# A change to a kernel

A Trainium2 kernel in raw Bass. Each change is traced through the code before it is run; then its result is given, and at the end why.

## The inputs

From the reference program:

~~~python
D_MODEL = 2048
BATCH = 1
SEQ = 256
DEPTH = 1
GDN_HEADS = 8
GDN_HEAD_DIM = 128
GDN_WIDTH = GDN_HEADS * GDN_HEAD_DIM
GDN_CONV = 4
GDN_CHUNK = 64
MOBA_HEADS = 8
MOBA_HEAD_DIM = 128
MOBA_WIDTH = MOBA_HEADS * MOBA_HEAD_DIM
MOBA_BLOCK = 256
MOBA_TOPK = 3
MOBA_QBLOCK = 64
ROPE_THETA = 500000.0
ROPE_DIM = MOBA_HEAD_DIM // 4
D_FF = 5632
FFN_CONV = 3
NORM_EPS = 1e-6
NEG_INF = -1e30
IN_SPLITS = (3 * GDN_WIDTH, GDN_HEADS, GDN_HEADS, GDN_WIDTH, 3 * MOBA_WIDTH, D_MODEL, D_MODEL)
IN_DIM = sum(IN_SPLITS)
MIX_WIDTH = D_MODEL
POOL_WIDTH = MIX_WIDTH // 2
RWKV_WIDTH = MIX_WIDTH - POOL_WIDTH
POOL_WINDOWS = (2, 4, 8, 16)
N_POOL_GROUPS = len(POOL_WINDOWS)
POOL_GROUP = POOL_WIDTH // N_POOL_GROUPS
HEAD_SIZE = 64
N_RWKV_HEADS = RWKV_WIDTH // HEAD_SIZE
D_DECAY_LORA = 64
D_AAA_LORA = 64
D_MV_LORA = 32
D_GATE_LORA = 160
D_FF_2 = 4 * D_MODEL
D_PLE = 256
GN_EPS = 64e-5
SHIFT_WIDTH = 3 * RWKV_WIDTH + D_DECAY_LORA + D_AAA_LORA + D_GATE_LORA
def setup_inputs(seed=0):
    out = dict(first_inputs(seed))
    for name, value in second_inputs(seed + 1).items():
        if name != "x":
            out[name + "_2"] = value
    return out
def setup_inputs(seed=0):
    import zlib
    import numpy as np
    out = dict(_drawn_inputs(seed))
    spreads = {}
    factors = {'ln1': 3.78,
     'gdn_norm': 6.972,
     'ln2': 3.351,
     'ffn_conv_bias': 6.657,
     'attn_norm_2': 3.914,
     'k_k_2': 59.2,
     'k_a_2': 3.153,
     'gn_g_2': 60.472,
     'gn_b_2': 63.992,
     'mlp_norm_2': 12.21,
     'ple_norm_2': 200.0,
     'final_norm_2': 21.348,
     'pool_scale_2': 3.318,
     'p_2': 8.0,
     'w_ple_gate_2': 8.0,
     'w_ple_proj_2': 8.0}
    for name, (base, spread) in spreads.items():
        noise = np.random.default_rng([zlib.crc32(name.encode()), seed]).standard_normal(out[name].shape)
        drawn = base * np.exp(spread * noise) if base else spread * noise
        out[name] = jnp.asarray(drawn.astype(out[name].dtype))
    for name, factor in factors.items():
        out[name] = (out[name] * factor).astype(out[name].dtype)
    return out
~~~

## The kernel

This version passes the check below. Parts that the changes do not touch are left out, as marked.

~~~python
import math
from contextlib import ExitStack
import numpy as np
import concourse.bass as bass
from concourse import mybir
F = mybir.dt.float32
FR = mybir.dt.float32r
I32 = mybir.dt.int32
ALU = mybir.AluOpType
ACT = mybir.ActivationFunctionType
AX = mybir.AxisListType
T = 256
D = 2048
# ... lines 14 to 34 left out
def constants():
# ... lines 36 to 54 left out
        same = (i[:, None] // (2 * b)) == (i[None, :] // (2 * b))
# ... lines 56 to 68 left out
    osel = np.zeros((128, 32))
    osel[:, 0:2] = 1.0
    put("osel", osel)
    hsel = np.zeros((128, 128))
# ... lines 73 to 84 left out
class Queue:
# ... lines 86 to 92 left out
    def wait(self, *tokens):
        for tok in tokens:
            if tok is None:
                continue
            sem, v = tok
            if self.seen.get(id(sem), 0) < v:
                self.seen[id(sem)] = v
                self.ops.append((sem, v))
                self.t = max(self.t, Queue.when(tok) + HOP)
    def do(self, fn, *tokens, chain=True, sig=True, cost=0.3):
        self.wait(*tokens)
        if chain:
            self.wait((self.sem, self.n) if self.n else None)
        self.ops.append((fn, self.sem if sig else None))
        self.t += cost
        if sig:
            return self.mark()
        return None
# ... lines 111 to 114 left out
    def dma(self, fn, sem, *tokens):
        self.wait(*tokens)
# ... lines 117 to 141 left out
NR = 3
NS = 4
def build(nc, io):
    with ExitStack() as ctx:
# ... lines 146 to 152 left out
        raw = sb("raw", [128, NR, 1024])
        shi = sb("shi", [128, NS, 1024], FR)
        slo = sb("slo", [128, NS, 1024], FR)
        at = nc.sbuf_base
# ... lines 157 to 163 left out
        AR = 21804
        rb = sb("rb", [128, T])[:, :]
        ar = sb("ar", [128, AR])
        psm = ctx.enter_context(nc.psum_tensor("psm", [128, 2, 1024], F))
        psb = ctx.enter_context(nc.psum_tensor("psb", [128, 4, 512], F))
        PE, V, A, P, SP = [Queue(sem(n), tail) for n, tail in
                           (("s_pe", PE_TAIL), ("s_v", 0.0), ("s_a", 0.0), ("s_p", 0.0), ("s_sp", 0.0))]
        s_raw = [sem(f"s_raw{i}") for i in range(NR)]
# ... lines 172 to 175 left out
        def C(name, a=0, n=None):
            s, k = CON[name]
            return con[:, s + a:s + a + (k - a if n is None else n)]
# ... lines 179 to 194 left out
        def gplan(key, w, row0, col0, ncols, nk, kc=2):
            tiles = [(w, row0 + 128 * k, kc, col0, ncols) for k in range(0, nk, kc)]
            plan.append((key, tiles))
        for g in range(6):
            gplan("moba", w_in, 0, 4112 + 512 * g, 512, 16)
        gplan("bd", w_in, 0, 3072, 16, 16, kc=16)
# ... lines 201 to 240 left out
            gplan("pg", io["w_ple_gate_2"][0], 0, 512 * g, 512, 16)
        tiles = [t for _, ts in plan for t in ts]
        def issue(j):
            w, r, kc, c, n = tiles[j]
            dst = raw[:, j % NR, 0:kc * n].rearrange("p (k n) -> p k n", k=kc)
            src = w[r:r + 128 * kc, c:c + n].rearrange("(k p) n -> p k n", p=128)
            SP.dma(lambda e: e.dma_start(dst, src), s_raw[j % NR], lo_tok.get(j - NR))
            begin = max(Queue.when(lo_tok.get(j - NR)) + 1.4, dma_free[0])
# ... lines 249 to 264 stand in the diff
        banks = [Bank(psb[:, i, :]) for i in range(4)]
        nb = [0]
        def bank():
            idle = [b for b in banks if not b.busy]
            b = min(idle, key=lambda b: max([Queue.when(t) for t in b.free], default=0.0))
            b.busy = True
            return b
        bgs = [[], [], []]
# ... lines 273 to 277 left out
        def bg_step(w):
            th = bgs[w]
            try:
                toks = next(th[0])
            except StopIteration:
                th.pop(0)
# ... lines 284 to 287 left out
        def bg_ready(until=0.0):
            asked = set()
            while True:
                lanes = [w for w in LANES if bgs[w] and w not in asked and due[w] <= max(PE.t, until)]
# ... lines 292 to 297 left out
        def fg_step():
            while fgs:
# ... lines 300 to 304 left out
        def fg_drain():
            while fgs:
                fg_step()
        def bg_until(done):
            while not done():
                lanes = [w for w in LANES if bgs[w]]
# ... lines 311 to 314 left out
        def bg_drain():
            bg_until(lambda: not any(bgs))
        def mm3(out, wh, wl, ah, al, nat, start, stop):
            ops = ((wh, ah), (wh, al), (wl, ah)) if not nat else ((ah, wh), (ah, wl), (al, wh))
            for i, (l, r) in enumerate(ops):
                PE.do(lambda e, l=l, r=r, st=(start and i == 0), sp=(stop and i == 2):
                      e.matmul(out, l, r, start=st, stop=sp, skip_group_check=True),
                      sig=False, chain=False, cost=0.0134 + 0.4167e-3 * r.shape[-1])
        def group(key, act, epi, needs=(), nat=False, fg=1):
            gkey, ts = plan[cur[0]]
            assert gkey == key, (gkey, key)
            cur[0] += 1
            nb[0] += 1
            slot = slots[nb[0] % 2]
            PE.wait(*needs)
            nk = sum(t[2] for t in ts)
# ... lines 331 to 338 stand in the diff
                sh = shi[:, j % NS, 0:kc * n].rearrange("p (k n) -> p k n", k=kc)
                sl = slo[:, j % NS, 0:kc * n].rearrange("p (k n) -> p k n", k=kc)
                for q in range(kc):
                    ah, al = act(k)
                    first, last = k == 0, k == nk - 1
                    if nat:
                        for t in range(2):
                            mm3(slot.ap[:, 512 * t:512 * t + n], sh[:, q, :], sl[:, q, :],
                                ah[:, 128 * t:128 * t + 128], al[:, 128 * t:128 * t + 128], True, first, last)
                    else:
                        for f in range((n + 127) // 128):
                            m = min(128, n - 128 * f)
                            mm3(slot.ap[0:m, 256 * f:256 * f + 256], sh[:, q, 128 * f:128 * f + m],
                                sl[:, q, 128 * f:128 * f + m], ah, al, False, first and f % 2 == 0, last)
                            if q < kc - 1 or f < (n + 127) // 128 - 1:
                                bg_ready()
                    k += 1
                fn, _ = PE.ops[-1]
# ... lines 357 to 364 stand in the diff
        def mms(lst, *tokens):
            PE.wait(*tokens)
            for i, (o, l, r, st, sp) in enumerate(lst):
                tok = PE.do(lambda e, o=o, l=l, r=r, st=st, sp=sp:
                            e.matmul(o, l, r, start=st, stop=sp, skip_group_check=True),
                            sig=(i == len(lst) - 1), chain=False,
                            cost=2 * max(0.112, 0.005 + 0.8334e-3 * columns(r)))
            return tok
        def trs(lst, *tokens):
            PE.wait(*tokens)
            for i, (o, a) in enumerate(lst):
                tok = PE.do(lambda e, o=o, a=a: e.transpose(o, a, C("ident")),
                            sig=(i == len(lst) - 1), chain=False, cost=0.112)
            return tok
        table = [None]
        def acost(ap, fn=ACT.Copy):
            own = {ACT.Sqrt: 1, ACT.Sin: 2, ACT.Ln: 3, ACT.Exp: 0, ACT.Tanh: 0}.get(fn, table[0])
# ... lines 382 to 386 left out
        def act(out, in_, fn, *tokens, scale=1.0, **kw):
            return A.do(lambda e: e.activation(out, in_, fn, scale=scale, **kw), *tokens, cost=acost(out, fn))
        def tt(out, a, b, op, *tokens, q=None):
            return (q or V).do(lambda e: e.tensor_tensor(out, a, b, op), *tokens, cost=vcost(out, q))
        def ts(out, a, s1, s2, o1, o2, *tokens, q=None):
            if o2 is None:
                return (q or V).do(lambda e: e.tensor_scalar(out, a, s1, None, o1), *tokens, cost=vcost(out, q))
            return (q or V).do(lambda e: e.tensor_scalar(out, a, s1, s2, o1, o2), *tokens, cost=vcost(out, q))
        def stt(out, a, s, b, o1, o2, *tokens):
            return V.do(lambda e: e.scalar_tensor_tensor(out, a, s, b, o1, o2), *tokens, cost=vcost(out))
        def rec(o, *tokens):
            return V.do(lambda e: e.reciprocal(o, o), *tokens, cost=0.16 + 6.3e-3 * columns(o))
        def hilo(h, l, src, *tokens, scale=1.0):
            ta = A.do(lambda e: e.activation(h, src, ACT.Copy, scale=scale), *tokens, cost=acost(h))
            if scale == 1.0:
                return V.do(lambda e: e.tensor_tensor(l, src, h.bitcast(F), ALU.subtract), ta, *tokens,
                            cost=vcost(l))
            return V.do(lambda e: e.scalar_tensor_tensor(l, src, scale, h.bitcast(F), ALU.mult, ALU.subtract),
                        ta, *tokens, cost=vcost(l))
# ... lines 406 to 408 left out
        for f in range(4):
            t_x.append(load(x[:, 4 * f:4 * f + 4, :], io["xt"][:, 4 * f:4 * f + 4, :]))
            if f < NR:
                issue(f)
        t_con = load(con[:, :], io["consts"])
        class Norm:
            def __init__(self, wname, ready, first=None, place=None, into=None):
                self.w, self.first, self.n, self.ready = wname, first, 0, ready
                self.h, self.l = into or (gh, gl)
                top = ar[:, AR - 3072:AR]
# ... lines 419 to 422 left out
                self.sq = self.sqs[0]
                self.toks, self.tp, self.rb = {}, [None, None], None
            def split(self, f, tok):
                for k in range(4 * f, 4 * f + 4):
                    ta = act(self.h[:, k, :], x[:, k, :], ACT.Copy, tok, *self.ready, scale=W(self.w, k, 1))
                for k in range(4 * f, 4 * f + 4):
                    self.toks[f] = stt(self.l[:, k, :], x[:, k, :], W(self.w, k, 1), self.h[:, k, :].bitcast(F),
                                       ALU.mult, ALU.subtract, ta)
            def squares(self, f, tok):
                for i in range(2 if self.first else 1):
# ... lines 433 to 435 left out
                    if i == 0:
                        ta = act(o, x[:, 4 * f:4 * f + 4, :].rearrange("p a b -> p (a b)"), ACT.Square, tok,
                                 self.tp[0], *self.ready)
                    else:
                        for k in range(4 * f, 4 * f + 4):
                            ta = act(o[:, 256 * (k % 4):256 * (k % 4) + 256], x[:, k, :], ACT.Square, tok,
                                     self.tp[1], scale=W(self.first, k, 1))
# ... lines 443 to 447 left out
            def part(self, f, tok):
                def first():
                    self.split(f, tok)
                    yield
                fgs.insert(0, first())
                fgs.append(self.squares(f, tok))
                if f == 3:
                    bgs[2].append(self.finish())
            def finish(self):
                while self.n < 4:
                    yield
                yield [t for t in self.tp if t]
                b = bank()
                n = 2 if self.first else 1
# ... lines 462 to 478 stand in the diff
                    self.r1 = r1
                b.free = (tv,)
                self.rb = tv
                yield ()
        hn = [None]
        def act_h(k):
            PE.wait(hn[0].toks[k // 4])
            return hn[0].h[:, k, :], hn[0].l[:, k, :]
        def need_rb():
            while hn[0].rb is None:
# ... lines 489 to 492 left out
        def in_rms(dst, ps, tp, *tokens):
            need_rb()
            return tt(dst, ps.rearrange("p (a b) -> p a b", a=4), bc(rb, 4), ALU.mult, tp, *tokens)
        class Al:
            def __init__(self, at=0):
                self.at = at
            def __call__(self, n, *shape):
                a = ar[:, self.at:self.at + n]
# ... lines 501 to 521 left out
        class Inv:
# ... lines 523 to 531 left out
            def run(self, mt, t_mt, inv_free, flat):
# ... lines 533 to 535 left out
                b = bank()
                m4 = b.ap.rearrange("p (m t n) -> p m t n", m=2, t=2)
                tp = trs([(m4[:, m // 2, m % 2, :], mt[:, m, :]) for m in range(4)], t_mt, *b.free)
                for t in range(2):
                    tt(SR[:, 1 - t, 1, :, :], mp[:, :, t, :], bc(C("nm0t"), 2), ALU.mult, t_mt, *inv_free, q=P)
                for t in range(2):
                    tq = tt(SR[:, t, 1, :, :], SR[:, t, 1, :, :], bc(C("ident"), 2), ALU.add, q=P)
                tt(L, mp[:, :, 0, :], m4[:, :, 1, :], ALU.add, tp, *inv_free)
                for t in range(2):
                    tv = tt(SR[:, t, 0, :, :], m4[:, :, t, :], bc(C("nm0"), 2), ALU.mult)
                b.free = (tv,)
                for t in range(2):
                    t_X = tt(SR[:, t, 0, :, :], SR[:, t, 0, :, :], bc(C("ident"), 2), ALU.add)
# ... lines 549 to 551 left out
                t_R = act(like(flat, 2), self.view(1, 2), ACT.Copy, t_X, tq)
                yield (t_X, tq)
                for l in range(6):
                    s = 2 << l
                    b = bank()
                    tp = mms([(like(b.ap[:, 128 * m:128 * m + 128], s), L[:, m, :], self.view(0, s, m), m == 0, True)
                              for m in range(2)], t_X, tq, *b.free)
                    tv = tt(Y, b.ap[:, 0:256].rearrange("p (a b) -> p a b", a=2), bc(C("lv", 128 * l, 128), 2),
# ... lines 560 to 562 left out
                    b, b2 = bank(), bank()
                    tp = mms([(b.ap[:, 128 * m:128 * m + 128], R[:, m, :], Y[:, m, :], m == 0, True)
                              for m in range(2)], tv, t_R, *b.free)
                    tp2 = mms([(b2.ap[:, 128 * m:128 * m + 128], Y[:, m, :], R[:, m, :], m == 0, True)
# ... lines 567 to 575 left out
                    if l < 5:
                        t_R = act(like(flat, 2 * s), self.view(1, 2 * s), ACT.Copy, toks[1])
                    yield (t_X,) if l < 5 else toks[1:]
                self.tok = toks[1]
        V.wait(t_par)
        A.wait(t_par)
        al = Al()
        gq, gk, gv = al(2048, 8), al(2048, 8), al(2048, 8)
        mbase = al.at
        mq, mk, mv = al(2048, 8), al(2048, 8), al(2048, 2)
        tbase = al.at
        al2 = Al(mbase)
        sz, mg = al2(2048, 8), al2(4096, 16)
        bd = al(32, 2)
        ls = al(160)
        wbase = al.at
# ... lines 592 to 599 stand in the diff
                yield from nm.squares(f, t_x[f])
            yield (t_con,)
            for q in (PE, V, A, P):
                q.wait(t_con)
            yield from nm.finish()
        bgs[2].append(first_norm())
        al = Al(wbase)
        rope_c, rope_s = al(256), al(256)
# ... lines 608 to 614 left out
        def sincos(out, quarter):
            V.do(lambda e: e.tensor_scalar(tmpa, ang, 1.0 / TWO_PI, quarter, ALU.mult, ALU.add))
            V.do(lambda e: e.tensor_scalar(tmpa, tmpa, MAGIC, None, ALU.add))
            V.do(lambda e: e.tensor_scalar(tmpa, tmpa, -MAGIC, None, ALU.add))
            V.do(lambda e: e.scalar_tensor_tensor(out, tmpa, -P1, ang, ALU.mult, ALU.add))
            V.do(lambda e: e.scalar_tensor_tensor(out, tmpa, -P2, out, ALU.mult, ALU.add))
            V.do(lambda e: e.scalar_tensor_tensor(out, tmpa, -P3, out, ALU.mult, ALU.add))
            V.do(lambda e: e.tensor_scalar(out, out, quarter * TWO_PI, 3.1415925, ALU.add, ALU.min))
            tv = V.do(lambda e: e.tensor_scalar(out, out, -3.1415925, None, ALU.max))
            return act(out, out, ACT.Sin, tv)
        tt_ = {}
        def tables():
            tt_["conv"] = ts(W("conv"), W("conv"), 0.5, None, ALU.mult, None)
            V.do(lambda e: e.tensor_copy(ang, posi.bitcast(I32)), t_pos)
            V.do(lambda e: e.tensor_scalar(ang, ang, C("invf"), None, ALU.mult))
# ... lines 630 to 632 left out
            yield (nm.rb,)
            b = bank()
            tp = trs([(b.ap[:, 128 * t:128 * t + 128], rb[:, 128 * t:128 * t + 128]) for t in range(2)],
                     nm.rb, *b.free)
            src = b.ap[:, 0:256].rearrange("p (a b) -> p a b", a=2)[:, :, 0]
            tt_["rbn"] = b_t = V.do(lambda e: e.tensor_copy(rbn, src), tp)
            b.free = (b_t,)
            yield ()
        bgs[2].append(tables())
# ... lines 642 to 649 left out
        def epi_v(g):
            def epi(ps, tp):
                bg_until(lambda: "rbn" in tt_)
                for t in range(2):
                    tok = act(mv[:, t, 512 * g:512 * g + 512], ps[:, 512 * t:512 * t + 512], ACT.Copy, tp, tt_["rbn"],
                              scale=rbn[:, t:t + 1])
# ... lines 656 to 658 left out
        hl_f, hh_f = lf[:, 0:2048], hf[:, 0:2048]
        mt0 = al.at
        mtmp = Al(mt0)
        bdr = ar[:, mt0 + 2192:mt0 + 2448]
# ... lines 663 to 667 left out
        def rope():
            while "rope" not in tt_:
                yield
            yield (tt_["rope"],)
            for buf, toks in ((mq, tq_), (mk, tk_)):
                for hp in range(4):
                    v2 = buf[:, 2 * hp:2 * hp + 2, :]
                    b = bank()
                    b2 = b.ap.rearrange("p (a b) -> p a b", a=2)
                    tp = mms([(b2, C("perm"), v2, True, True)], toks[hp // 2], *b.free)
                    tpl = tt(t1, v2, bc(rope_c, 2), ALU.mult, toks[hp // 2], tt_["rope"], q=P)
                    tv = tt(t2, b2, bc(rope_s, 2), ALU.mult, tp, tt_["rope"])
                    b.free = (tv,)
                    tv = tt(v2, t1, t2, ALU.add, tpl, tp)
                    P.wait(tv)
# ... lines 683 to 689 stand in the diff
            t_of = tro[-1]
            P.wait(tro[-1])
            A.wait(tro[-1])
            yield (tro[-1],)
            for h in range(w, 8, 2):
                b = bank()
                tp = mms([(b.ap[:, 0:128], mq[:, h, 0:128], mk[:, h, 0:128], True, True),
                          (b.ap[:, 128:384], mq[:, h, 128:256], mk[:, h, :], False, True)], tro[-1], *b.free)
                def ends(ap):
                    return ap[:, 0:512].rearrange("p (a b) -> p a b", a=2)[:, :, 0:128]
                tv = tt(ends(sm), ends(b.ap), bc(C("cm"), 2), ALU.add, tp)
                ta = act(sm[:, 128:256], b.ap[:, 128:256], ACT.Copy, tv)
                b.free = (ta,)
                yield (ta,)
                V.wait(ta)
                V.do(lambda e: e.tensor_reduce(st[:, 0:1], sm[:, 0:128], AX.X, ALU.max))
                V.do(lambda e: e.tensor_reduce(st[:, 1:2], sm[:, 128:384], AX.X, ALU.max), cost=0.45)
                tv = ts(st[:, 2:4], st[:, 0:2], -scale, None, ALU.mult, None)
                A.do(lambda e: e.activation(sm[:, 0:128], sm[:, 0:128], ACT.Exp, scale=scale, bias=st[:, 2:3],
                                            accum_out=st[:, 4:5]), tv)
                ta = A.do(lambda e: e.activation(sm[:, 128:384], sm[:, 128:384], ACT.Exp, scale=scale,
                                                 bias=st[:, 3:4], accum_out=st[:, 5:6]), tv, cost=0.6)
                yield (ta,)
                V.do(lambda e: e.reciprocal(st[:, 6:8], st[:, 4:6]), ta)
                ts(sm[:, 0:128], sm[:, 0:128], st[:, 6:7], None, ALU.mult, None)
                tv = ts(sm[:, 128:384], sm[:, 128:384], st[:, 7:8], None, ALU.mult, None)
                yield (tv,)
                b = bank()
                tp = trs([(b.ap[:, 128 * i:128 * i + 128], sm[:, 128 * i:128 * i + 128]) for i in range(3)],
                         tv, *b.free)
                ta = act(pt, b.ap[:, 0:384], ACT.Copy, tp)
                b.free = (ta,)
                V.wait(tp)
                yield (ta,)
                b = bank()
                tp = mms([(b.ap[:, 0:256], mv[:, 0, 128 * h:128 * h + 128], pt[:, 0:256], True, False),
                          (b.ap[:, 128:256], mv[:, 1, 128 * h:128 * h + 128], pt[:, 256:384], False, True)],
                         ta, *tv_, *b.free)
                ta = act(of, b.ap[:, 0:256], ACT.Copy, tp, t_of)
                b.free = (ta,)
                t_of = hilo(hh[:, 8 + h, :], hl[:, 8 + h, :], of, ta)
# ... lines 731 to 757 stand in the diff
        for g in range(2):
            group("moba", act_h, epi_copy(mk[:, 4 * g:4 * g + 4, :], tk_))
        for g in range(2):
            group("moba", act_h, epi_v(g), nat=True)
        bgs[0].append(rope())
        bdt = []
        def epi_bd(ps, tp):
            need_rb()
            bdt.append(tt(bdr[0:16, :], ps[0:16, 0:256], rb[0:16, :], ALU.mult, tp))
# ... lines 767 to 773 left out
        kdec = ls[:, 80:88]
        ea = ls[:, 88:96]
        dk = {}
        def decays():
            yield (bdt[0],)
            b = bank()
            PE.wait(bdt[0], *b.free)
            for t in range(2):
                tp = PE.do(lambda e, b=b, t=t: e.transpose(b.ap[:, 16 * t:16 * t + 16],
                                                           bdr[0:16, 128 * t:128 * t + 128],
                                                           C("ident")[0:16, 0:16]),
                           chain=False, sig=(t == 1), cost=0.112)
            tv = V.do(lambda e, b=b: e.tensor_copy(bd, b.ap[:, 0:32].rearrange("p (a b) -> p a b", a=2)), tp)
            b.free = (tv,)
            ta = act(beta, bd[:, :, 0:8], ACT.Tanh, tv, scale=0.5)
            dk["beta"] = ts(beta, beta, 0.5, 0.5, ALU.mult, ALU.add, ta)
# ... lines 790 to 793 left out
            ta = act(y2, y2, ACT.Exp, scale=-1.0)
            yield (ta,)
            tv = ts(y2, y2, 1.0, None, ALU.add, None, ta)
            ta = act(y2, y2, ACT.Ln, tv)
            yield (ta,)
            stt(y1, y1, 0.0, y2, ALU.max, ALU.add, ta)
            dk["g"] = t_g = stt(gg, y1, -1.0, bc(ea, 2), ALU.mult, ALU.mult)
            yield (t_g,)
            b = bank()
            utri_i = C("utri", 128, 128)
            tp = mms([(b.ap[:, 0:16], utri_i, gg.rearrange("p a b -> p (a b)"), True, True),
                      (b.ap[:, 16:24], C("ones"), gg[:, 0, :], False, True)], t_g, *b.free)
            ts(ngc, b.ap[:, 0:16].rearrange("p (a b) -> p a b", a=2), -1.0, None, ALU.mult, None, tp)
            tv = tt(kdec, b.ap[:, 16:24], ngc[:, 0, :], ALU.add)
            b.free = (tv,)
            dk["kdec"] = act(kdec, kdec, ACT.Exp, tv)
            yield ()
        bgs[2].append(decays())
# ... lines 812 to 814 left out
        def epi_gdn(g):
            dst = (gq, gk, gv)[g // 2][:, 4 * (g % 2):4 * (g % 2) + 4, :]
            def conv(tv):
                tq = None
                for s in range(4):
                    o = dst if s == 0 else cth
                    if s > 1:
                        for f in range(4):
                            tq = stt(dst[:, f, s:256], craw[:, f, 0:256 - s], W("conv", (3 - s) * 24 + 4 * g + f, 1),
                                     dst[:, f, s:256], ALU.mult, ALU.add, tq)
                        yield
                        continue
                    for f in range(4):
                        ta = act(o[:, f, s:256], craw[:, f, 0:256 - s], ACT.Copy, tv, tt_["conv"], g_tok.get(g - 1), tq,
                                 scale=W("conv", (3 - s) * 24 + 4 * g + f, 1))
                    if s:
                        tq = tt(dst[:, :, s:256], dst[:, :, s:256], cth[:, :, s:256], ALU.add, ta, q=P)
                    yield
                ta = act(cth, dst, ACT.Tanh, tq)
# ... lines 834 to 839 stand in the diff
                tv = in_rms(craw, ps, tp)
                fgs.append(conv(tv))
                return (tv,)
            return epi
        for g in range(6):
            group("gdn", act_h, epi_gdn(g))
        z_tok = []
        def epi_z(g):
            def epi(ps, tp):
                dst = sz[:, 4 * g:4 * g + 4, :]
                tv = in_rms(dst, ps, tp)
                ta = act(cth2, dst, ACT.Tanh, tv, scale=0.5)
                stt(dst, cth2, 1.0, dst, ALU.add, ALU.mult, ta)
                z_tok.append(ts(dst, dst, W("gnorm"), 0.5, ALU.mult, ALU.mult))
                A.wait(z_tok[-1])
                return (tv,)
            return epi
        al = Al(wbase)
# ... lines 858 to 860 left out
        gdn_al.append(Pieces([hh_f, hl_f, al(256)]))
        ya_tok, yo_tok = [], {}
        def gdn(w):
            al = gdn_al[w]
            gT, mt, qkt = al(512, 4), al(512, 4), al(512, 4)
            inv = Inv(al(1024), al(512))
            vn = al(512, 2, 2)
            kd = al(256, 2)
            eb = al(256, 2)
# ... lines 870 to 882 stand in the diff
                hs = (2 * hp, 2 * hp + 1)
                mats = [(h, t) for h in hs for t in range(2)]
                for m, (h, t) in enumerate(mats):
                    ta = act(gT[:, m, :], C("ones"), ACT.Copy, t_g, te, scale=gg[:, t, h:h + 1])
                yield (ta, te)
                PE.wait(te)
                b = bank()
                b4 = b.ap.rearrange("p (a b) -> p a b", a=4)
                tp = mms([(b4[:, m, :], gT[:, m, :], G1, m == 0, True) for m in range(4)], ta, *b.free)
                bk = bank()
                k4 = bk.ap.rearrange("p (a b) -> p a b", a=4)
                tpk = mms([(k4[:, m, :], gk[:, h, 128 * t:128 * t + 128], gk[:, h, 128 * t:128 * t + 128],
                            m == 0, True) for m, (h, t) in enumerate(mats)], tn, *bk.free)
                ta = act(eb, b4[:, 1:4:2, :], ACT.Exp, tp, te)
                for m, (h, t) in enumerate(mats):
                    tv = ts(gT[:, m, :], b4[:, m, :], ngc[:, t, h:h + 1], 0.0, ALU.add, ALU.min, tp, ta)
# ... lines 899 to 901 left out
                tq = tt(mt, gT, bc(G0, 4), ALU.mult, te, q=P)
                bq = bank()
                q4 = bq.ap.rearrange("p (a b) -> p a b", a=4)
                tpq = mms([(q4[:, m, :], gk[:, h, 128 * t:128 * t + 128], gq[:, h, 128 * t:128 * t + 128],
                            m == 0, True) for m, (h, t) in enumerate(mats)], tn, *bq.free)
                yield (tq, tpq)
                for m, (h, t) in enumerate(mats):
                    tv = stt(mt[:, m, :], k4[:, m, :], beta[:, t, h:h + 1], mt[:, m, :],
# ... lines 910 to 915 left out
                kg = gk[:, hs[0]:hs[0] + 2, 128:256]
                tt(kg, kg, eb, ALU.mult, ta, tpk, tpq, q=P)
                t_kg = tt(gq[:, hs[0]:hs[0] + 2, 128:256], gq[:, hs[0]:hs[0] + 2, 128:256], eb, ALU.mult, tpq, q=P)
                b = bank()
                b4 = b.ap.rearrange("p (a b) -> p a b", a=4)
                tp = trs([(b4[:, m, :], gv[:, h, 128 * t:128 * t + 128]) for m, (h, t) in enumerate(mats)],
                         g_tok[5], g_tok[4], *b.free)
                ta = act(vn, b.ap.rearrange("p (a b c) -> p a b c", a=2, b=2), ACT.Copy, tp)
                b.free = (ta,)
                b = bank()
                tp = trs([(b.ap[:, 128 * i:128 * i + 128], gk[:, h, 0:128]) for i, h in enumerate(hs)], *b.free)
                for i, h in enumerate(hs):
                    ta = act(kd[:, i, :], b.ap[:, 128 * i:128 * i + 128], ACT.Copy, tp, t_kdec,
                             scale=kdec[:, h:h + 1])
# ... lines 930 to 932 left out
                yield from inv.run(mt, t_mt, (te,) if te else (), mt[:, 0:2, :].rearrange("p a b -> p (a b)"))
                b = bank()
                tp = mms([(b.ap[:, 128 * i:128 * i + 128], inv.XT(2 * i), vn[:, i, 0, :], i == 0, True)
                          for i in range(2)], inv.tok, t_vn, *b.free)
                for i, h in enumerate(hs):
                    ta = act(u0[:, i, :], b.ap[:, 128 * i:128 * i + 128], ACT.Copy, tp, te,
                             scale=beta[:, 0, h:h + 1])
                b.free = (ta,)
                yield (ta,)
                b = bank()
                tp = mms([(b.ap[:, 128 * i:128 * i + 128], kd[:, i, :], u0[:, i, :], i == 0, True)
                          for i in range(2)], ta, *b.free)
                ta = act(S, b.ap[:, 0:256].rearrange("p (a b) -> p a b", a=2), ACT.Copy, tp, t_kg)
                b.free = (ta,)
                yield (ta, t_kg)
                b = bank()
                tp = mms([(b.ap[:, 128 * i:128 * i + 128], kg[:, i, :], S[:, i, :], i == 0, True)
                          for i in range(2)], ta, t_kg, *b.free)
                tv = tt(vn1, vn[:, :, 1, :], b.ap[:, 0:256].rearrange("p (a b) -> p a b", a=2),
                        ALU.subtract, tp, te)
                b.free = (tv,)
                yield (tv,)
                b = bank()
                tp = mms([(b.ap[:, 128 * i:128 * i + 128], inv.XT(2 * i + 1), vn1[:, i, :], i == 0, True)
                          for i in range(2)], tv, *b.free)
                for i, h in enumerate(hs):
                    ta = act(vn1[:, i, :], b.ap[:, 128 * i:128 * i + 128], ACT.Copy, tp,
                             scale=beta[:, 1, h:h + 1])
                b.free = (ta,)
                yield (ta, t_q, t_kg)
                b = bank()
                lst = []
                for i, h in enumerate(hs):
                    o = b.ap[:, 256 * i:256 * i + 256]
                    lst += [(o[:, 0:128], u0[:, i, :], qkt[:, 2 * i, :], i == 0, True),
                            (o[:, 128:256], vn1[:, i, :], qkt[:, 2 * i + 1, :], False, False),
                            (o[:, 128:256], S[:, i, :], gq[:, h, 128:256], False, True)]
                tp = mms(lst, ta, t_q, t_kg, *b.free)
                te = tp
                o2 = gv[:, hs[0]:hs[0] + 2, :]
                act(o2, b.ap.rearrange("p (a b) -> p a b", a=2), ACT.Copy, tp)
                ta = act(sq, b.ap, ACT.Square, tp)
# ... lines 975 to 990 stand in the diff
                yo_tok[hp] = te = tv
                yield ()
        for w in range(2):
            bgs[w].append(gdn(w))
        for g in range(2):
            group("z", act_h, epi_z(g))
        mg_tok = {}
        ga = [b[:, o:o + 1024].rearrange("p (a b) -> p a b", a=4) for b in (hf, lf) for o in (2048, 3072)]
        gate_tok = [None, None]
        def epi_gate(dst, *tokens):
            def epi(ps, tp):
                tv = in_rms(dst, ps, tp, gate_tok[1], *tokens)
                gate_tok[0] = act(dst, dst, ACT.Tanh, tv, scale=0.5)
                return (tv,)
            return epi
        def epi_branch(g, second):
            def epi(ps, tp):
                p4 = ps.rearrange("p (a b) -> p a b", a=4)
                dst = mg[:, 4 * g:4 * g + 4, :]
                if not second:
                    tv = stt(dst, cth2, 1.0, p4, ALU.add, ALU.mult, tp, gate_tok[0])
                    mg_tok[g] = gate_tok[1] = tv
                    return (tv,)
                tv = stt(cth2, ga[g], 1.0, p4, ALU.add, ALU.mult, tp, gate_tok[0])
                mg_tok[g] = tt(dst, dst, cth2, ALU.add)
                th.append(hilo(gh[:, 4 * g:4 * g + 4, :], gl[:, 4 * g:4 * g + 4, :], dst, mg_tok[g], gates_end,
                               scale=0.5))
# ... lines 1018 to 1021 left out
        for g in range(4):
            group("gate", act_h, epi_gate(cth2))
            if g == 0:
                bg_until(lambda: len(yb_tok) == 8)
                y_last = yb_tok[-2:]
            group("branch", act_y(8), epi_branch(g, False), needs=y_last)
        y_done = pe_tok[cur[1] - 1]
        for g in range(4):
            group("gate", act_h, epi_gate(ga[g], y_done))
        gates_end = pe_tok[cur[1] - 1]
        bg_until(lambda: len(yo_tok) == 4)
        for hp in range(4):
            ya_tok.append(hilo(hh[:, 2 * hp:2 * hp + 2, :], hl[:, 2 * hp:2 * hp + 2, :],
                               gv[:, 2 * hp:2 * hp + 2, :], *yo_tok.values()))
        th = []
# ... lines 1037 to 1047 left out
        nm = Norm("ln2", (pe_tok[cur[1] - 1], mg_tok[3]), into=(hh, hl))
        def act_m(k):
            PE.wait(th[k // 4])
# ... lines 1051 to 1053 left out
        while 3 not in nm.toks:
# ... lines 1055 to 1060 left out
        V.do(lambda e: e.tensor_scalar(W("fconv").rearrange("p (a b) -> p a b", a=3)[:, :, 0:n44],
                                       W("fconv").rearrange("p (a b) -> p a b", a=3)[:, :, 0:n44],
                                       0.5, None, ALU.mult))
        tw = ts(W("fbias", 0, n44), W("fbias", 0, n44), 0.5, None, ALU.mult, None)
        A.wait(tw, t_h[-1])
        V.wait(t_h[-1])
        u_tok = {}
        def epi_up(g, val):
            dst = uv if val else ug
            base = (n44 if val else 0) + 4 * g
            def conv(tv):
                for f in range(4):
                    c = base + f
                    ta = act(dst[:, f, :], craw[:, f, :], ACT.Identity, tv, u_tok.get(g - 1),
                             scale=W("fconv", 2 * 88 + c, 1), bias=W("fbias", c, 1))
                for f in range(4):
                    c = base + f
                    for s in (1, 2):
                        tv = stt(dst[:, f, s:256], craw[:, f, 0:256 - s], W("fconv", (2 - s) * 88 + c, 1),
# ... lines 1080 to 1082 left out
                if not val:
                    ta = act(cth, ug, ACT.Tanh, tv)
                    stt(ug, cth, 1.0, ug, ALU.add, ALU.mult, ta)
                    yield
                else:
# ... lines 1088 to 1090 left out
                    u_tok[g] = hilo(gh[:, o:o + 4, :], gl[:, o:o + 4, :], uv, tx, dn_tok.get(g - 2))
# ... lines 1092 to 1103 left out
        dn_tok[-1] = dn_tok[-2] = pe_tok[cur[1] - 1]
        wfa = par[:, PAR["ln1"][0]:PAR["ln1"][0] + 16]
        t_wfa = tt(wfa, W("fn1"), W("attn"), ALU.mult, t_h[-1])
        A.wait(t_wfa)
# ... lines 1108 to 1122 left out
        while 3 not in nm.toks:
# ... lines 1124 to 1150 left out
        P.wait(ready)
        V.wait(ready)
        A.wait(ready)
# ... lines 1154 to 1157 left out
        A.wait(t_small)
# ... lines 1159 to 1172 left out
        def pool(g, t_u):
            for wi in (2 * g, 2 * g + 1):
# ... lines 1175 to 1178 left out
                    V.do(lambda e, f=f, u=u: e.tensor_tensor_scan(pc[:, f, :], C("ones", 0, 16), u[:, f, 0:16], 0.0,
                                                             ALU.mult, ALU.add), t_u, x_done[-1])
# ... lines 1181 to 1201 left out
                for f in range(2):
                    ta = act(gh[:, 2 * wi + f, :], bk.ap[:, 256 * f:256 * f + 256], ACT.Copy, tp,
                             scale=W("pscale", 2 * wi + f, 1))
# ... lines 1205 to 1230 left out
        def epi_rkv(j, h):
            dst = (zr, zk, zv)[j]
            def mix(tv):
                for f in range(4):
                    ta = act(dst[:, 4 * h + f, :], rraw[:, f, :], ACT.Copy, tv, pooled.get(3) if h else None,
                             scale=omu[:, 8 * j + 4 * h + f:8 * j + 4 * h + f + 1])
# ... lines 1237 to 1265 left out
        def keys(h):
            yield (z_toks[(2, h)],)
            for f in range(4):
                ta = act(rraw[:, f, :], zk[:, 4 * h + f, :], ACT.Square, z_toks[(2, h)],
                         scale=W("k_k", 4 * h + f, 1))
# ... lines 1271 to 1291 left out
        def rwkv(c, s):
# ... lines 1293 to 1302 left out
            te = s.te
# ... lines 1304 to 1309 left out
            row = slice(32 * (c % 4), 32 * (c % 4) + 32)
            PE.wait(t_wu, t_au, t_gu, t_gv, *l_tok)
# ... lines 1312 to 1324 left out
            tv = V.do(lambda e: e.tensor_tensor_scan(lw, C("reset"), lw, 0.0, ALU.mult, ALU.add),
                      cost=0.69)
# ... lines 1327 to 1380 left out
            P.wait(t_G)
            first_inv.append(c)
            steps = rinv.run(G[:, :, 1, 0, :], t_G, (), t1)
            first = next(steps)
# ... lines 1385 to 1450 left out
        for h in range(2):
# ... lines 1452 to 1456 left out
            if h == 0:
# ... lines 1458 to 1465 left out
                A.wait(tz)
                V.wait(tz)
# ... lines 1468 to 1483 left out
        while 3 not in nm.toks:
# ... lines 1485 to 1494 left out
        A.wait(t_pp)
# ... lines 1496 to 1520 left out
        while 3 not in nm.toks:
# ... lines 1522 to 1559 left out
        SP.wait((s_out, 16 * nout[0]))
# ... lines 1561 to 1612 left out
~~~

## The check

Each version is built for the chip and then run in the instruction-level simulator with its race detector on. The run must end, and the outputs must be finite and agree with the reference within bounds. A version can fail by a data race, a semaphore race, a deadlock, NaN or inf, wrong values, a read of memory that it has not written, or a refusal by the build. The simulator fills memory that was never written with NaN and refuses most reads of bytes that still belong to an earlier tile. The race detector takes semaphore waits and drains, with what follows from them, as order. Queue order serves between TensorE's matmuls and transposes, except in the row-tile case below; on another engine it does not order a compute instruction's write after an earlier compute instruction's read, whatever the distance. It also counts as data races, when nothing orders them, two engines on one PSUM bank and 32-partition quadrant, reads included; two matmuls from different row tiles of one tiling mode into one bank and quadrant; and two Pool instructions in which different Q7 cores both read or both write the same 16 partitions, the cores being counted from each operand's start partition. A wait on an engine's compute instruction covers its earlier compute instructions. Most reads of SBUF or PSUM bytes last written under another tensor's name are refused, padding included.

## Change 1, to the kernel above

~~~diff
--- before.py
+++ after.py
@@ -249,16 +249,26 @@
             dma_free[0] = begin + 2.2
             Queue.ends[(id(s_raw[j % NR]), 16 * (j // NR + 1))] = dma_free[0]
         lo_tok, pe_tok = {}, {}
-        def split(j):
+        hi_tok = {}
+        def split_hi(j):
+            if j >= len(tiles):
+                return
             w, r, kc, c, n = tiles[j]
             m = kc * n
             s, q = j % NS, j % NR
             landed = (s_raw[q], 16 * (j // NR + 1))
-            th = A.do(lambda e: e.activation(shi[:, s, 0:m], raw[:, q, 0:m], ACT.Copy),
-                      landed, pe_tok.get(j - NS), chain=False, cost=0.22 + 0.82e-3 * m)
+            hi_tok[j] = A.do(lambda e: e.activation(shi[:, s, 0:m], raw[:, q, 0:m], ACT.Copy),
+                             landed, pe_tok.get(j - NS), chain=False, cost=0.22 + 0.82e-3 * m)
+        def split_lo(j):
+            if j >= len(tiles):
+                return
+            w, r, kc, c, n = tiles[j]
+            m = kc * n
+            s, q = j % NS, j % NR
+            landed = (s_raw[q], 16 * (j // NR + 1))
             lo_tok[j] = V.do(lambda e: e.tensor_tensor(slo[:, s, 0:m], raw[:, q, 0:m],
                                                        shi[:, s, 0:m].bitcast(F), ALU.subtract),
-                             landed, th, chain=False, cost=0.16 + 1.04e-3 * m)
+                             landed, hi_tok[j], chain=False, cost=0.16 + 1.04e-3 * m)
             if j + NR < len(tiles):
                 issue(j + NR)
         slots = [Bank(psm[:, i, :]) for i in range(2)]
@@ -331,8 +341,6 @@
             k = 0
             for ti, (w, r, kc, c, n) in enumerate(ts):
                 j = cur[1]
-                if j + NS - 1 < len(tiles):
-                    split(j + NS - 1)
                 first_toks = (lo_tok[j], *(slot.free if ti == 0 else ()))
                 bg_ready(max(Queue.when(t) for t in first_toks))
                 PE.wait(*first_toks)
@@ -357,8 +365,10 @@
                 PE.ops[-1] = (fn, PE.sem)
                 pe_tok[j] = PE.mark()
                 cur[1] += 1
+                split_hi(j + NS)
                 if ti == len(ts) - 1:
                     slot.free = epi(slot.ap, pe_tok[j])
+                split_lo(j + NS)
                 for _ in range(fg):
                     fg_step()
                 bg_ready()
@@ -462,17 +472,15 @@
                 tp = mms([(b.ap[:, 256 * i:256 * i + 256], C("ones"), self.acc[i][:, 256 * k:256 * k + 256],
                            i == 0 and k == 0, k == 3) for i in range(n) for k in range(4)],
                          *self.tp, *b.free)
-                tv = ts(rb, b.ap[:, 0:256], 1.0 / D, 1e-6, ALU.mult, ALU.add, tp)
-                ta = act(rb, rb, ACT.Sqrt, tv)
+                ta = act(rb, b.ap[:, 0:256], ACT.Sqrt, tp, scale=1.0 / D, bias=C("eps", 0, 1))
                 yield (ta,)
                 tv = rec(rb, ta)
                 if self.first:
                     r1, r2 = self.sq[:, 0:256], self.sq[:, 256:512]
                     V.do(lambda e: e.tensor_copy(r1, rb))
                     tt(r2, r1, r1, ALU.mult)
-                    stt(r2, b.ap[:, 256:512], 1.0 / D, r2, ALU.mult, ALU.mult)
-                    tv = ts(r2, r2, 1e-6, None, ALU.add, None)
-                    ta = act(r2, r2, ACT.Sqrt, tv)
+                    tv = stt(r2, b.ap[:, 256:512], 1.0 / D, r2, ALU.mult, ALU.mult)
+                    ta = act(r2, r2, ACT.Sqrt, tv, bias=C("eps", 0, 1))
                     yield (ta,)
                     rec(r2, ta)
                     tv = tt(rb, r1, r2, ALU.mult)
@@ -592,8 +600,8 @@
         nm = Norm("ln1", ())
         for f in range(4):
             nm.split(f, t_x[f])
-            if f < NS - 1:
-                split(f)
+            split_hi(f)
+            split_lo(f)
         hn[0] = nm
         def first_norm():
             for f in range(4):
@@ -683,7 +691,7 @@
                     tro.append(tv)
                     yield ()
             for w in range(2):
-                bgs[w] += [moba(w), qk_norm(w)]
+                bgs[w].append(moba(w))
         def moba(w):
             scale = 128 ** -0.5
             sm, st, pt, of = msets[w]
@@ -731,27 +739,31 @@
                 yb_tok.append(t_of)
                 yield ()
         g_tok, qn_tok = {}, {}
-        def qk_norm(w):
-            sq0 = (ar[:, wbase + 1024:wbase + 1536], hh_f[:, 0:512])[w]
-            t_m = yb_tok[-1]
-            for buf, sc, first in ((gq, 128 ** -0.5, 0), (gk, 1.0, 2)):
-                for hp in range(w, 4, 2):
-                    while first + hp // 2 not in g_tok:
-                        yield
-                    v2 = buf[:, 2 * hp:2 * hp + 2, :]
-                    ta = act(sq0, v2, ACT.Square, g_tok[first + hp // 2], t_m)
-                    b = bank()
-                    yield (ta, *b.free)
-                    tp = mms([(b.ap, C("ones"), sq0, True, True)], ta, *b.free)
-                    tv = ts(sq0, b.ap, 1e-6, None, ALU.add, None, tp)
-                    b.free = (tv,)
-                    ta = act(sq0, sq0, ACT.Sqrt, tv)
-                    yield (ta,)
-                    rec(sq0, ta)
-                    tn = stt(v2, v2, sc, sq0.rearrange("p (a b) -> p a b", a=2), ALU.mult, ALU.mult)
-                    A.wait(tn)
-                    yield (tn,)
-            qn_tok[w] = tn
+        def heads_norm(g):
+            buf = (gq, gk)[g // 2][:, 4 * (g % 2):4 * (g % 2) + 4, :]
+            sq, rr = hh_f[:, 0:1024].rearrange("p (a b) -> p a b", a=4), hh_f[:, 1024:1280]
+            yield (g_tok[g],)
+            ta = act(sq, buf, ACT.Square, g_tok[g])
+            yield (ta,)
+            b = bank()
+            tp = mms([(b.ap[32 * f:32 * f + 32, 0:256], C("osel"), sq[:, f, :], True, True) for f in range(4)],
+                     ta, *b.free)
+            ta = act(rr, b.ap[:, 0:256], ACT.Sqrt, tp, bias=C("eps", 0, 1))
+            b.free = (ta,)
+            yield (ta,)
+            tv = rec(rr, ta)
+            yield (tv,)
+            for f in range(4):
+                row = slice(32 * f, 32 * f + 32)
+                b = bank()
+                tp = mms([(b.ap[:, 0:256], C("hsel")[row, :], rr[row, :], True, True)], tv, *b.free)
+                tn = stt(buf[:, f, :], buf[:, f, :], 128 ** -0.5 if g < 2 else 1.0, b.ap[:, 0:256],
+                         ALU.mult, ALU.mult, tp)
+                b.free = (tn,)
+                if f % 2:
+                    yield ()
+            A.wait(tn)
+            qn_tok[g] = tn
         yb_tok = []
         for g in range(2):
             group("moba", act_h, epi_copy(mq[:, 4 * g:4 * g + 4, :], tq_))
@@ -834,6 +846,8 @@
                 yield
                 V.wait(tq)
                 g_tok[g] = stt(dst, cth, 1.0, dst, ALU.add, ALU.mult, ta)
+                if g < 4:
+                    bgs[2].append(heads_norm(g))
                 yield
             def epi(ps, tp):
                 fg_drain()
@@ -870,13 +884,13 @@
             u0, S = al(256, 2), eb
             vn1 = kd
             sq = inv.Y
-            while len(yb_tok) < 8 or 5 not in g_tok or len(qn_tok) < 2 or "kdec" not in dk:
+            while len(yb_tok) < 8 or 5 not in g_tok or len(qn_tok) < 4 or "kdec" not in dk:
                 yield
             t_g, t_beta, t_kdec = dk["g"], dk["beta"], dk["kdec"]
-            yield (g_tok[5], *yb_tok[-2:], qn_tok[w])
+            yield (g_tok[5], *yb_tok[-2:], qn_tok[3])
             for q in (PE, A, V, P):
-                q.wait(g_tok[5], *yb_tok[-2:], qn_tok[w])
-            tn = qn_tok[w]
+                q.wait(g_tok[5], *yb_tok[-2:], qn_tok[3])
+            tn = qn_tok[3]
             G0, G1 = C("utri", 0, 128), C("utri", 128, 128)
             te = None
             for hp in range(w, 4, 2):
@@ -975,16 +989,21 @@
                 b.free = (ta,)
                 yield (ta,)
                 b = bank()
-                tp = mms([(b.ap, C("ones"), sq, True, True)], ta, *b.free)
-                te = tp
-                tv = ts(sq, b.ap, 1.0 / 128, 1e-6, ALU.mult, ALU.add, tp)
-                b.free = (tv,)
-                ta = act(sq, sq, ACT.Sqrt, tv)
-                yield (ta, *z_tok)
-                rec(sq, ta)
+                tp = mms([(b.ap[32 * i:32 * i + 32, 0:256], C("osel"), sq[:, 256 * i:256 * i + 256], True, True)
+                          for i in range(2)], ta, *b.free)
+                rr = sq[0:64, 0:256]
+                ta = act(rr, b.ap[0:64, 0:256], ACT.Sqrt, tp, scale=1.0 / 128, bias=C("eps", 0, 1)[0:64, :])
+                b.free = (ta,)
+                yield (ta,)
+                tv = rec(rr, ta)
                 while len(z_tok) < 2:
                     yield
-                tt(o2, o2, sq.rearrange("p (a b) -> p a b", a=2), ALU.mult)
+                yield (tv, *z_tok)
+                for i in range(2):
+                    b = bank()
+                    te = mms([(b.ap[:, 0:256], C("hsel")[32 * i:32 * i + 32, :], sq[32 * i:32 * i + 32, 0:256],
+                               True, True)], tv, *b.free)
+                    b.free = (tt(o2[:, i, :], o2[:, i, :], b.ap[:, 0:256], ALU.mult, te),)
                 tv = tt(o2, o2, sz[:, hs[0]:hs[0] + 2, :], ALU.mult, *z_tok)
                 P.wait(tv)
                 A.wait(tv)
~~~

### Trace

1. Hunks in order.
- H1: `split` becomes `split_hi` (ScalarE, `shi`) and `split_lo` (VectorE, `slo`, then `issue(j + NR)`); touches `s_raw`, `pe_tok`, `hi_tok`, `lo_tok`.
- H2/H3: the split of tile `j + NS - 1` before the matmuls becomes a split of `j + NS` after `pe_tok[j]`, with `epi` between the halves.
- H4: `Norm.finish` drops the VectorE `ts`; ScalarE reads `b.ap[:, 0:256]` and writes `rb`, bias `C("eps", 0, 1)`.
- H5: four tiles are split at the start instead of three.
- H6: `qk_norm` leaves the lanes.
- H7: `heads_norm(g)`: `sq`, `rr` in `hh_f[:, 0:1280]`, `osel` matmuls into four quadrants, `hsel` matmuls, `qn_tok[g]`.
- H8: `conv` appends `heads_norm(g)` to `bgs[2]`.
- H9: `gdn` waits on `qn_tok[3]`.
- H10: the gdn output norm uses `osel`, `hsel`, `rr = sq[0:64, 0:256]`.

2. H1, H2, H3, H5. Start: `issue` 0, 1, 2; `split_lo(0)` issues tile 3 into raw slot 0 behind `lo_tok[0]`. `split_hi(3)` waits `(s_raw[0], 32)`, the second DMA on that semaphore. Trip j=0: `split_hi(4)` writes `shi` slot 0 after `pe_tok.get(0)`, just set; it waits `(s_raw[1], 32)`, issued by `split_lo(1)`. `split_lo(4)` follows `hi_tok[4]`, so it is also after the TensorE read of `slo` slot 0. Trip j=10: tile 14, slot 2, raw slot 2, value 80, issued by `split_lo(11)` at trip 7 behind `lo_tok[11]`, so one DMA per semaphore is in flight. `lo_tok[j]` is set four trips before use. The last four trips return on `j >= len(tiles)`. The weight ring is closed by `pe_tok.get(j - NS)` and `lo_tok.get(j - NR)`.

3. H4, bank. ScalarE reads the bank after `tp`. With `first`, VectorE reads `b.ap[:, 256:512]` after `rec(rb, ta)` waited on `ta`. `b.free = (tv,)` is a VectorE token behind `ta` in both branches. No two engines meet in the bank.

4. H4, the write of `rb`. The old writer was `ts(rb, ...)` on VectorE, chained behind every earlier VectorE read of `rb` in `in_rms` and `epi_bd`. The new writer is ScalarE, waiting on `tp` and its own chain. Are earlier readers of `rb` covered? `tp` follows `self.tp`, which follows ScalarE squares waiting `tok` and `*self.ready`. For "ln2", `ready` holds `mg_tok[3]`, a VectorE token later than the last gate `in_rms`; a wait covers that engine's earlier instructions. The TensorE transposes of `rb` in `tables` precede `tp` in TensorE order. The later norms are built in lines left out. For the printed norm the order holds through `self.ready`.

5. `eps`, `osel`, `hsel`. `osel` and `hsel` appear in `constants()`; the definition of "eps" and the fill of `hsel` are left out, and no verdict rests on them. `first_norm` makes A wait `t_con` before `finish`.

6. H7, shapes. `C("osel")` is [128, 32], `sq[:, f, :]` is [128, 256], the output is 32 partitions from 32f. K=128, so these are column tiles, which the Trainium skill's PSUM page allows in one bank on disjoint partitions; each `start=True` clears only its own quadrant. All 32 partitions are written, zeros beyond rows 0 and 1, so the Sqrt gives sqrt(eps) there and stays finite. The `hsel[row, :]` matmuls are row tiles with K=32; each takes `bank()`, and a reused bank waits `b.free = (tn,)`, which follows the earlier `tp`. The `stt` has one PSUM input. Successive g run in sequence on lane 2: `A.wait(tn)` with tn behind the last `hsel` matmul orders the next Square and Sqrt after all TensorE reads of `sq` and `rr`.

7. H7, placement. `hh_f = hf[:, 0:2048]`; `gdn_al` uses `hh_f` as scratch, and moba writes `hh[:, 8 + h, :]`, columns 2048 upward if `hh` views `hf`, outside 0:1280. `msets` is defined in lines 663 to 667, left out. The removed `qk_norm` waited `t_m = yb_tok[-1]` and ran behind `moba(w)` on its lane; lane 0 used `ar` at `wbase + 1024`, which is the rope area shared with moba temporaries (`mt0`), and lane 1 used `hh_f[:, 0:512]`. The question is whether `msets[1]` lies in `hh_f`. `hl_f, hh_f` are defined together just above `mtmp = Al(mt0)` and `msets`, and `heads_norm` waits only `g_tok[g]` while moba may still run on lanes 0 and 1. The dropped wait is printed, the overlap is not. `bdr` sits at `mt0 + 2192`, so `mtmp` holds 2192 words: rope's `t1`, `t2` take 1024, one set takes about 512 + 8 + 384 + 256 = 1160, total 2184 plus padding. Two sets alone would take 2320, more than 2192. So the second set lies elsewhere or reuses `t1`, `t2`; `hl_f` or `hh_f` are the candidates. The suspicion stays open.

8. H9. `len(qn_tok) < 4` holds `gdn` until all four norms are traced. `qn_tok[3]` is the last VectorE `stt` and covers g = 0 to 2, and through `tp` the TensorE reads of `hh_f`, before gdn reuses it as scratch. Lane 2 is stepped by `bg_until`, so tracing ends.

9. H8. `buf` is read by the Square after `g_tok[g]` and rewritten by `stt` after `tp`, which follows that Square. `conv` for g+1 writes another `dst`. Nothing is left unordered here.

10. H10. The `osel` matmuls read `sq[:, 0:512]` after `ta`; the Sqrt overwrites `sq[0:64, 0:256]` after `tp`. Bias and input start at partition 0. The `hsel` matmuls for i = 0, 1 use `bank()` each, guarded by `b.free`. `te` ends as the final `tv`, chained behind the `tt` that waited on the second matmul, so the next `inv.run` write of `Y` is after the TensorE reads. The Square's write of `sq` is unchanged. `o2` is written by ScalarE before `ta`, reached through `rec(rr, ta)`. The removed `te = tp` is superseded by `te = tv`.

11. Bank holding. In H7 and H10 every `bank()` is followed by its `b.free` without a yield between, so fewer banks are held than in `qk_norm`, which yielded while holding one.

12. Weighing. No printed line gives a certain fault. The riskiest new access is the Square into `hh_f[:, 0:1024]`, which lost the wait on `yb_tok[-1]`; it collides only if a moba set lies in those columns, which the printed lines do not show. Against gdn it is closed by `q.wait(g_tok[5], *yb_tok[-2:], qn_tok[3])`, and between norms by `A.wait(tn)`. The second risk is the ScalarE write of `rb`, closed for ln2 by `mg_tok[3]` in `ready`. Both risks would appear as a data race. On the printed lines the forecast is a pass, with moderate confidence.

Verdict before the run: it passes the check (chance of passing: 57 in 100).

### Result

The version passed the check. It also gave the right result on a Trainium2 chip.

## Why change 1 passed

A near version failed with a data race:

~~~text
PsumBankConflict: PSUM bank conflict (core 0): PE WRITE(psb) and the earlier PE WRITE(psb) both use PSUM bank 4, partitions 0-31, and nothing orders them: the earlier instruction is PE instruction #1639 and engine PE is only synchronized with PE instructions through #1548. PSUM collision: two Tensor Engine matmuls from different row tiles (stationary operands at SBUF partitions 0 and 32, tiling mode 32x128) write the same PSUM bank quadrant (partitions 0-127 and 0-127) without ordering. The PE array runs different row tiles of one tiling mode concurrently; on trn2 this is NRT error 1004 (PSUM_COLLISION) at 4 or more fp32 columns per matmul and silently wrong sums at 1-2 columns.
[cut]
~~~

From that version to this one:

~~~diff
--- before.py
+++ after.py
@@ -754,13 +754,13 @@
             tv = rec(rr, ta)
             yield (tv,)
-            for i in range(2):
-                b = bank()
-                tp = mms([(b.ap[:, 256 * f:256 * f + 256], C("hsel")[64 * i + 32 * f:64 * i + 32 * f + 32, :],
-                           rr[64 * i + 32 * f:64 * i + 32 * f + 32, :], f == 0, True) for f in range(2)], tv, *b.free)
-                v2 = buf[:, 2 * i:2 * i + 2, :]
-                tn = stt(v2, v2, 128 ** -0.5 if g < 2 else 1.0, b.ap.rearrange("p (a b) -> p a b", a=2),
+            for f in range(4):
+                row = slice(32 * f, 32 * f + 32)
+                b = bank()
+                tp = mms([(b.ap[:, 0:256], C("hsel")[row, :], rr[row, :], True, True)], tv, *b.free)
+                tn = stt(buf[:, f, :], buf[:, f, :], 128 ** -0.5 if g < 2 else 1.0, b.ap[:, 0:256],
                          ALU.mult, ALU.mult, tp)
                 b.free = (tn,)
-                yield ()
+                if f % 2:
+                    yield ()
             A.wait(tn)
             qn_tok[g] = tn
@@ -1000,9 +1000,9 @@
                     yield
                 yield (tv, *z_tok)
-                b = bank()
-                te = tp = mms([(b.ap[:, 256 * i:256 * i + 256], C("hsel")[32 * i:32 * i + 32, :],
-                                sq[32 * i:32 * i + 32, 0:256], i == 0, True) for i in range(2)], tv, *b.free)
-                tv = tt(o2, o2, b.ap.rearrange("p (a b) -> p a b", a=2), ALU.mult, tp)
-                b.free = (tv,)
+                for i in range(2):
+                    b = bank()
+                    te = mms([(b.ap[:, 0:256], C("hsel")[32 * i:32 * i + 32, :], sq[32 * i:32 * i + 32, 0:256],
+                               True, True)], tv, *b.free)
+                    b.free = (tt(o2[:, i, :], o2[:, i, :], b.ap[:, 0:256], ALU.mult, te),)
                 tv = tt(o2, o2, sz[:, hs[0]:hs[0] + 2, :], ALU.mult, *z_tok)
                 P.wait(tv)
~~~

The most exposed places were the `hsel` matmuls in `heads_norm` and in the gdn output norm. Each uses a 32-partition slice, `C("hsel")[row, :]` or `C("hsel")[32 * i:32 * i + 32, :]`, so each is a different row tile writing all 128 partitions. The Trainium skill's PSUM page states that different row tiles may not access one bank at the same time and that software must synchronize them. The check's rules likewise deny them queue order.

This version calls `b = bank()` once per row tile, inside `for f in range(4)` and `for i in range(2)`. If a bank comes round again, the matmul waits on `*b.free`, the VectorE token that itself waited on the earlier matmul (`tp` or `te`).

The near version put two row tiles into one `mms` list on one bank, at columns `256 * f` in `heads_norm` and `256 * i` in `gdn`, with no semaphore between them. Its message names stationary operands at partitions 0 and 32, tiling mode 32x128, bank 4. Both hunks contain such a pair. It is likely the first trip in `heads_norm`, since `gdn` waits for `qn_tok[3]`. Disjoint columns do not help, because the rule goes by bank and quadrant.

The `osel` matmuls share a bank safely: they contract over 128 partitions and each writes its own quadrant.

The trace in hindsight. Steps 6 and 10 decided it: one `bank()` per `hsel` row tile, reuse behind `b.free`. Step 12 ranked two other risks first and omitted this one.

Step 11 holds: in H7 and H10 no yield stands between a `bank()` and its `b.free`, while `qk_norm` yielded holding one. The gain is H7's alone, since the removed gdn lines also held no bank across a yield.

Step 7 rested on left-out lines and guessed the `msets` sizes; step 5 rested on the unseen "eps" and `hsel` fill; step 4 covered the printed norms, not the later ones. The pass settles these: no race on `hh_f[:, 0:1280]` or `rb` was reported, and the values agree.

To carry over. When a change adds matmuls of one tiling mode whose stationary operands start at different 32-partition offsets, check that each writes its own PSUM bank or quadrant, or comes behind a semaphore wait that follows the previous one or an explicit TensorE drain; different columns of one bank and TensorE queue order are not enough.
